# A change to a kernel

A Trainium2 kernel in raw Bass. Each change is traced through the code before it is run; then its result is given, and at the end why.

## The inputs

From the reference program:

~~~python
D_MODEL = 1024
BATCH = 1
SEQ = 256
DEPTH = 2
N_MEM = 256
EPS = 1e-6
NEG_INF = -1e30
MOBA_HEADS = 8
MOBA_HEAD_DIM = 64
MOBA_WIDTH = MOBA_HEADS * MOBA_HEAD_DIM
MOBA_BLOCK = 256
MOBA_TOPK = 3
MOBA_Q_CHUNK = 32
ROPE_THETA = 10000.0
SSM_WIDTH = 512
SSM_GROUP = 16
SSM_GROUPS = SSM_WIDTH // SSM_GROUP
SSM_STATE = 64
DT_MIN = 1e-3
DT_MAX = 1e-1
GDN_HEADS = 4
GDN_HEAD_DIM = 128
GDN_WIDTH = GDN_HEADS * GDN_HEAD_DIM
GDN_CONV = 4
GDN_CHUNK = 64
XA_HEADS = 4
XA_HEAD_DIM = 128
XA_WIDTH = XA_HEADS * XA_HEAD_DIM
D_FF = 2816
N_EXPERTS = 8
TOP_K = 2
N_DENSE = (DEPTH + 1) // 2
N_MOE = DEPTH // 2
N_BRANCH = 3
IN_SIZES = (MOBA_WIDTH, MOBA_WIDTH, MOBA_WIDTH,
            SSM_WIDTH,
            GDN_WIDTH, GDN_WIDTH, GDN_WIDTH,
            GDN_HEADS, GDN_HEADS,
            GDN_WIDTH,
            D_MODEL, D_MODEL, D_MODEL)
D_IN = 3 * MOBA_WIDTH + SSM_WIDTH + 4 * GDN_WIDTH + 2 * GDN_HEADS + N_BRANCH * D_MODEL
~~~

The reference program's inputs, by name, type and shape:

~~~text
x: float32 [1, 256, 1024]
mem: float32 [1, 256, 1024]
positions: int32 [1, 256]
norm_mix: float32 [2, 1024]
w_in: float32 [2, 1024, 7176]
ssm_a_re: float32 [2, 32, 64]
ssm_a_im: float32 [2, 32, 64]
ssm_log_dt: float32 [2, 32]
ssm_b_re: float32 [2, 32, 64, 16]
ssm_b_im: float32 [2, 32, 64, 16]
ssm_c_re: float32 [2, 32, 16, 64]
ssm_c_im: float32 [2, 32, 16, 64]
ssm_d: float32 [2, 512]
ssm_w_glu: float32 [2, 512, 2048]
gdn_conv: float32 [2, 4, 1536]
gdn_a_log: float32 [2, 4]
gdn_dt_bias: float32 [2, 4]
gdn_norm: float32 [2, 128]
w_up_moba: float32 [2, 512, 1024]
w_up_gdn: float32 [2, 512, 1024]
w_out: float32 [2, 1024, 1024]
norm_xa: float32 [2, 1024]
norm_mem: float32 [2, 1024]
xa_wq: float32 [2, 1024, 512]
xa_wk: float32 [2, 1024, 512]
xa_wv: float32 [2, 1024, 512]
xa_wo: float32 [2, 512, 1024]
norm_ffn: float32 [2, 1024]
ffn_w_gate: float32 [1, 1024, 2816]
ffn_w_up: float32 [1, 1024, 2816]
ffn_w_down: float32 [1, 2816, 1024]
moe_w_router: float32 [1, 1024, 8]
moe_w_gate: float32 [1, 8, 1024, 2816]
moe_w_up: float32 [1, 8, 1024, 2816]
moe_w_down: float32 [1, 8, 2816, 1024]
norm_final: float32 [1024]
~~~

## The kernel

This version passes the check below. Parts that the changes do not touch are left out, as marked.

~~~python
import math
from contextlib import ExitStack
import concourse.bass as bass
from concourse import mybir
def hybrid_trunk(nc: bass.Bass, x_d, mem_d, positions_d, norm_mix_d, w_in_d, a_re_d, a_im_d, log_dt_d,
                 b_re_d, b_im_d, c_re_d, c_im_d, ssm_d_d, w_glu_d, conv_d, a_log_d, dt_bias_d,
                 gdn_norm_d, w_up_moba_d, w_up_gdn_d, w_out_d, norm_xa_d, norm_mem_d, wq_d, wk_d, wv_d,
                 wo_d, norm_ffn_d, ffn_gate_d, ffn_up_d, ffn_down_d, router_d, moe_gate_d, moe_up_d,
                 moe_down_d, norm_final_d, out_d):
    F32 = mybir.dt.float32
    I32 = mybir.dt.int32
    ALU = mybir.AluOpType
# ... lines 13 to 15 left out
    SEQ, D = x_d.shape[1], x_d.shape[2]
    DEPTH = w_in_d.shape[0]
    NT = SEQ // P
    KD = D // P
    W = w_up_moba_d.shape[1]
    KW = W // P
    EPS = 1e-6
    NEG = -1e30
    MH, MD = 8, 64
# ... lines 25 to 28 left out
    NQ = 4
    D_FF = ffn_gate_d.shape[2]
    FC = 256
# ... lines 32 to 49 left out
    HS = 128
    def in_cols(l, c0):
        return [(w_in_d[l].rearrange("(k p) n -> p k n", p=P)[:, :, c0:c0 + 512], 0, 512)]
    def half_width(w, l):
        return [(w[l].rearrange("(k p) n -> p k n", p=P), 0, D)]
    def glu_cols(l, n):
        v = w_glu_d[l].rearrange("(k p) (s n) -> s p k n", p=P, s=2)
        return [(v[s, :, :, n * 512:(n + 1) * 512], s * 512, D) for s in range(2)]
# ... lines 58 to 68 left out
    U_GLU, U_UPM, U_WK, U_WV, U_UPG, U_OUT, U_WQ, U_WO = 14, 16, 17, 18, 19, 20, 22, 23
# ... lines 70 to 91 left out
    with ctx:
# ... lines 93 to 114 left out
        ring = sb("ring", [P, NSLOT * SLOT])
        x = sb("x", [P, NT, D])
# ... lines 117 to 127 left out
        gates = sb("gates", [P, NT, 3 * D])
# ... lines 129 to 134 left out
        h_tok = gates[:, :, :].rearrange("p t n -> p (t n)")[:, 2 * D:4 * D].rearrange("p (t n) -> p t n", t=NT)
        gain_out = ring[:, NPIECE * PIECE:NPIECE * PIECE + D]
# ... lines 137 to 149 left out
        before = sb("before", [P, P])
# ... lines 151 to 186 left out
        rstd_diag = gates[:, 1, 2 * D:2 * D + SEQ].rearrange("p (t n) -> p t n", t=NT)
# ... lines 188 to 197 left out
        ang, turns = spare_half(0, 0)[:, 0:NQ * HS], spare_half(0, 0)[:, NQ * HS:2 * NQ * HS]
# ... lines 199 to 241 left out
        xkT = gates[:, 0, 0:D].rearrange("p (h n) -> p h n", h=XH)
        x_v = gates[:, 0, D:2 * D].rearrange("p (m n) -> p m n", m=NT)
# ... lines 244 to 266 left out
        y_e = rf.take(D)
        HG_AT = 6656
        assert rf.at <= HG_AT
        h_e = phase[:, HG_AT:HG_AT + D]
        row_buf = [ring[:, NPIECE * PIECE + D:NPIECE * PIECE + 2 * D], h_e]
# ... lines 272 to 274 left out
        h_rows_d = nc.dram_tensor("h_rows_d", (NE * SEQ, D), F32, kind="Internal").ap()
        y_rows_d = nc.dram_tensor("y_rows_d", ((NE - 1) * P + 1, D), F32, kind="Internal").ap()
        MIX = 4
        assert MIX * 2 * GRP <= 6 * NT * W + 2 * D
# ... lines 279 to 286 left out
        fx_e = [over("fx_e0", [P, 2, KD, P], phase_at + 4 * op_at),
                over("fx_e1", [P, 2, KD, P], qk_at + 4 * (6 * NT * W + 4 * D))]
# ... lines 289 to 292 left out
        assert 4 * HGRP <= 6 * NT * W + 2 * D and end_at + 2 * HGRP <= PH
# ... lines 294 to 297 left out
        KBEG_AT, VBETA_AT, KDEC_AT, EROW_AT = (12 * SEQ + (1 + i) * NT * GH * GD for i in range(4))
        g_r = [over("g_hi", [P, KW, SEQ], phase_at + 4 * KBEG_AT), over("g_lo", [P, KW, SEQ], phase_at + 4 * KDEC_AT)]
        merged_r = [over("merged_hi", [P, KD, SEQ], hT_at)[:, :, :], over("merged_lo", [P, KD, SEQ], phase_at + 4 * EROW_AT)[:, :, :]]
        up_tmp = [phase[:, VBETA_AT + t * 512:VBETA_AT + (t + 1) * 512] for t in range(NT)]
# ... lines 302 to 325 left out
        x_r = [over("xo_hi", [P, XH, SEQ], phase_at), over("xo_lo", [P, XH, SEQ], qk_at + 4 * (6 * NT * W + 3 * D))]
        wo_even = over("wo_even", [P, 4 * GRP], qk_at)
        wo_mem = over("wo_mem", [P, 2 * GRP], hT_at + 4 * KD * SEQ)
        wo_gate = over("wo_gate", [P, GRP], qk_at + 4 * (6 * NT * W + 4 * D))
# ... lines 330 to 341 left out
        gain_bc = gates[:, :, :].rearrange("p t n -> p (t n)")[:, 5 * D:6 * D]
# ... lines 343 to 348 left out
        split_hi, split_lo, split_used = sem("split_hi"), sem("split_lo"), sem("split_used")
# ... lines 350 to 364 left out
        b_bar_ready, pad_ready, pad_ps, bct_ready = sem("b_bar_ready"), sem("pad_ready"), sem("pad_ps"), sem("bct_ready")
        bu_ready, bu_read, h_rot, y_read = sem("bu_ready"), sem("bu_read"), sem("h_rot"), sem("y_read")
        gel_in, gel_t, y_ready = sem("gel_in"), sem("gel_t"), sem("y_ready")
        mtr_ps, mtr_ready = sem("mtr_ps"), sem("mtr_ready")
        ms_ready, ms_neg, ms_exp, ms_norm, ms_tr, ms_pT, ms_o = (
            sem(n) for n in ("ms_ready", "ms_neg", "ms_exp", "ms_norm", "ms_tr", "ms_pT", "ms_o"))
        up_ps, up_used = sem("up_ps"), sem("up_used")
        glu_ps, glu_th, glu_used = sem("glu_ps"), sem("glu_th"), sem("glu_used")
        cv_tap, cv_pre, cv_th, cv_ready, cv_sq, cv_ss, cv_rs, kq_ready = (
            sem(n) for n in ("cv_tap", "cv_pre", "cv_th", "cv_ready", "cv_sq", "cv_ss", "cv_rs", "kq_ready"))
        g_z, gate_tanh, g_ln, g_step, gc_ps, gc_sb, g_bexp, g_diag, row_ps = (
            sem(n) for n in ("g_z", "gate_tanh", "g_ln", "g_step", "gc_ps", "gc_sb", "g_bexp", "g_diag", "row_ps"))
        dec_in, dec_ready, kv_ps, kv_evac, kk_ps, a_ready, qk_ready = (
            sem(n) for n in ("dec_in", "dec_ready", "kv_ps", "kv_evac", "kk_ps", "a_ready", "qk_ready"))
        xz_init, m_ready, w_ps, w_evac, xz_ps, xz_ready = (
            sem(n) for n in ("xz_init", "m_ready", "w_ps", "w_evac", "xz_ps", "xz_ready"))
        uw_in, uw_ps, w_done, qd_ready = (sem(n) for n in ("uw_in", "uw_ps", "w_done", "qd_ready"))
        vn_ps, vn_ready, o_ps, su_ps, s_ready, o_evac = (
            sem(n) for n in ("vn_ps", "vn_ready", "o_ps", "su_ps", "s_ready", "o_evac"))
        diag_ready, row_rstd_ps = sem("diag_ready"), sem("row_rstd_ps")
        og_ss, og_rs, og_ready, og_ps = sem("og_ss"), sem("og_rs"), sem("og_ready"), sem("og_ps")
        x_hi, x_lo = sem("x_hi"), sem("x_lo")
        mg_ready, mg_ps, wo_ps, wo_used = sem("mg_ready"), sem("mg_ps"), sem("wo_ps"), sem("wo_used")
        memn_ready, xk_ps, xk_sb = sem("memn_ready"), sem("xk_ps"), sem("xk_sb")
        xs_ps, xs_neg, xs_exp, xs_norm, xs_tr, xs_pT, xs_o = (
            sem(n) for n in ("xs_ps", "xs_neg", "xs_exp", "xs_norm", "xs_tr", "xs_pT", "xs_o"))
        xo_ps, xo_used = sem("xo_ps"), sem("xo_used")
        rl_ps, rl_d, rl_e, comb_ready = (sem(n) for n in ("rl_ps", "rl_d", "rl_e", "comb_ready"))
        gain_in, h_gain, place_ready = (sem(n) for n in ("gain_in", "h_gain", "place_ready"))
        matrix_ready, he_ps, sm_ps, sm_ready, ye_ready, sc_ps, sc_used = (
            sem(n) for n in ("matrix_ready", "he_ps", "sm_ps", "sm_ready", "ye_ready", "sc_ps",
                             "sc_used"))
        gu_th, gu_a, act_ready, act_tr, actT_ready, y_added = (
# ... lines 398 to 403 stand in the diff
            if j < U_GLU:
                return fill_ready, NFILL * l + 2 * (j - U_Q) + 2
            return {U_UPM: (up_ps, 8 * l + 4), U_GLU: (glu_ps, 4 * l + 2), U_GLU + 1: (glu_ps, 4 * l + 4),
                    U_UPG: (up_ps, 8 * l + 8), U_OUT: (wo_ps, 4 * l + 2), U_OUT + 1: (wo_ps, 4 * l + 4),
                    U_WK: (xk_ps, 6 * l + 2), U_WV: (xk_ps, 6 * l + 4), U_WQ: (xk_ps, 6 * l + 6),
                    U_WO: (xo_ps, 4 * l + 4)}[j]
        def slot(j):
            return ring[:, (j % NSLOT) * SLOT:(j % NSLOT) * SLOT + SLOT]
        def experts_before(l):
            return sum(experts(m) for m in range(l))
        SPLIT_UNITS = [U_LATE + i for i in range(NLATE)] + [U_GLU, U_GLU + 1, U_UPM, U_UPG, U_OUT, U_OUT + 1, U_WO]
        FIRST_SPLIT = {j: 4 * i for i, j in enumerate(SPLIT_UNITS)}
        FIRST_SPLIT.update({U_Q: -8, U_Q + 1: -4})
        UNIT_SPLITS = 4 * len(SPLIT_UNITS)
        NFILL = 2 * (U_GLU - U_Q)
        F_LATE = 2 * (U_LATE - U_Q)
        F_CONV = 2 * (U_CONV - U_Q)
        NEVAC = NFILL - 4
        def unit_splits(l):
            return 6 * NCH * experts_before(l) + (UNIT_SPLITS + 8) * l
        def splits_before(l):
            return unit_splits(l) + UNIT_SPLITS
        X_H, X_M, X_G, X_MG, X_XO, XS = 0, 2, 6, 6 + NT, 10 + NT, 10 + NT + XH
        X_E = -2
        def xs_base(l):
            return (XS + 2) * l
        def gu_at(c, i):
            return i if isinstance(c, int) and c == 0 else c * 6 + (i - 2)
        def down_at(c, i):
            return 6 * NCH - 2 + i if isinstance(c, int) and c == NCH - 1 else c * 6 + (8 + i)
        def gu_buf(c, i):
            return i + 2 if isinstance(c, int) and c == 0 else i
        def down_buf(c, i):
# ... lines 437 to 500 left out
        def bank_turn(n, c, up):
            return n * (2 * NFULL + 1) + 2 * c + up
# ... lines 503 to 511 left out
        def _(sp):
            x_v_ = x_d[0].rearrange("(t p) n -> p t n", p=P)
            sp.dma_start(x[:, :, :], x_v_).then_inc(x_in, 16)
            def load(pieces, l, j):
                for src, at, width in pieces:
                    n = src.shape[2]
                    dst = slot(j)[:, 0:4096].rearrange("p (k w) -> p k w", w=width)[:, :, at:at + n]
                    sp.dma_start(dst, src).then_inc(slot_full[j % NSLOT], 16)
            def layer_units(l):
                for j, pieces in enumerate(mixer_units(l)):
# ... lines 522 to 528 left out
            def dense_chunks(l):
                gate, up, down = (w[l // 2] for w in (ffn_gate_d, ffn_up_d, ffn_down_d))
                gate = gate.rearrange("(k p) (c f) -> c p k f", p=P, f=FC)
                up = up.rearrange("(k p) (c f) -> c p k f", p=P, f=FC)
                down = down.rearrange("(c k p) n -> c p k n", p=P, k=FC // P)
                first = splits_before(l)
                def gate_up(c, s):
                    gu = ring[:, s * SLOT:s * SLOT + 4096].rearrange("p (k b f) -> p k b f", b=2, f=FC)
                    sp.dma_start(gu[:, :, 0, :], gate[c]).then_inc(slot_full[s], 16)
                    sp.dma_start(gu[:, :, 1, :], up[c]).then_inc(slot_full[s], 16)
                def down_(c, s):
                    sp.dma_start(ring[:, s * SLOT + 4096:(s + 1) * SLOT].rearrange("p (k n) -> p k n", n=D),
# ... lines 541 to 565 left out
            def expert_pieces(l):
                gate, up, down = (w[l // 2] for w in (moe_gate_d, moe_up_d, moe_down_d))
                gate = gate.rearrange("e (k p) f -> e p k f", p=P)
                up = up.rearrange("e (k p) f -> e p k f", p=P)
# ... lines 570 to 578 left out
                def load_down(e, n, c):
                    s, to = place_for("d", n, c)
                    k0, k1 = c * FW // P, min((c + 1) * FW, D_FF) // P
                    sp.dma_start(to[:, 0:(k1 - k0) * D].rearrange("p (k n) -> p k n", n=D),
                                 down[e][:, k0:k1, :]).then_inc(piece_full[s], 16)
                def one_pass(p):
                    for e in range(NE):
                        n = p * NE + e
                        for c in range(NFULL):
                            for kind, w in (("g", gate), ("u", up)):
# ... lines 589 to 598 left out
                        sp.dma_start(both[:, :, 1, :], up[e][:, :, NFULL * FW:D_FF]).then_inc(piece_full[s], 16)
# ... lines 600 to 612 left out
        def _(pool):
# ... lines 614 to 631 left out
            for i, e in enumerate((EPS, 4.0 * EPS, 1.0)):
# ... lines 633 to 676 left out
            def angle_table(l, q):
# ... lines 678 to 684 left out
                link(nc.gpsimd.tensor_scalar(turns, ang, 1.0 / TWO_PI, MAGIC, ALU.mult, ALU.add))
                link(nc.gpsimd.tensor_scalar(turns, turns, -MAGIC, None, ALU.add))
                link(nc.gpsimd.tensor_scalar(s_half, turns, C1, None, ALU.mult))
                link(nc.gpsimd.tensor_tensor(ang, ang, s_half, ALU.subtract))
                link(nc.gpsimd.tensor_scalar(s_half, turns, C2, None, ALU.mult))
                link(nc.gpsimd.tensor_tensor(ang, ang, s_half, ALU.subtract))
                nc.gpsimd.tensor_scalar(ang, ang, PI_IN, -PI_IN, ALU.min, ALU.max).then_inc(tab_ang, 1)
            for l in range(DEPTH):
# ... lines 693 to 699 left out
                for c, w in enumerate((c_re_d, c_im_d)):
# ... lines 701 to 749 left out
        def _(act):
# ... lines 751 to 756 left out
            for i, w in enumerate((norm_mix_d, norm_xa_d, norm_mem_d, norm_ffn_d)):
# ... lines 758 to 765 left out
            def squares(src, t, scratch, sums):
                nc.scalar.activation(scratch[:, :, :].rearrange("p k n -> p (k n)")[:, t * D:(t + 1) * D],
                                     src[:, t, :], ACT.Square, accum_out=sums[:, t:t + 1]).then_inc(norm_sq, 1)
            def sum_squares(src, n, scratch=None, sums=ss, out=rstd, tiles=range(NT)):
                for t in tiles:
                    squares(src, t, h_tok if scratch is None else scratch, sums)
                act.wait_ge(norm_sq, NT * (n + 1))
                link(nc.scalar.activation(sums, sums, ACT.Ln, scale=1.0 / D, bias=eps_col[:, 0:1]))
# ... lines 774 to 796 left out
            def unit_split_hi(l, j, groups):
                for i in groups:
# ... lines 799 to 809 left out
                    if j == U_OUT + 1:
                        act.wait_ge(split_used, unit_splits(l) + FIRST_SPLIT[U_UPG] + 4)
# ... lines 812 to 875 left out
            for l in range(DEPTH):
# ... lines 877 to 911 left out
                def late_out(n_):
                    for t in range(NT):
                        f = F_LATE + 2 * n_ + t
                        act.wait_ge(fill_ready, NFILL * l + f + 1)
                        src = B[2 * (n_ % 2) + t][:, :]
                        if n_ < 2:
                            nc.scalar.activation((v_tok, z_tok)[n_][:, t, :], src, ACT.Copy,
# ... lines 919 to 923 left out
                        nc.scalar.activation(gates[:, t, g * 512:(g + 1) * 512], src, ACT.Tanh,
# ... lines 925 to 975 left out
                    if s < 2:
                        unit_split_hi(l, U_GLU + 1, [2 + s])
                    if s >= 3 and s % 2 == 1:
                        moba_oT((s - 3) // 2)
                def keys_copy(b):
                    act.wait_ge(xk_ps, 6 * l + b + 1)
                    nc.scalar.activation(xkT[:, 2 * b:2 * b + 2, :], B[3 if b else 2][:, :].rearrange("p (c n) -> p c n", n=SEQ),
                                         ACT.Copy).then_inc(xk_sb, 1)
                def values_copy(b):
                    act.wait_ge(xk_ps, 6 * l + 2 + b + 1)
                    nc.scalar.activation(x_v[:, b, :], B[2 + b][:, :], ACT.Copy).then_inc(xk_sb, 1)
                def first_taps(js):
                    for j in js:
                        nc.scalar.activation(cv[:, j, :], raw[:, j, 0:SEQ], ACT.Copy,
                                             scale=p_conv[:, 48 * l + j:48 * l + j + 1]).then_inc(cv_tap, 1)
                def conv_tanh(i):
                    act.wait_ge(cv_pre, 3 * l + i + 1)
                    nc.scalar.activation(silu_tmp[i], cv[:, 4 * i:4 * i + 4, :].rearrange("p c n -> p (c n)"), ACT.Tanh,
                                         scale=0.5).then_inc(cv_th, 1)
                act.wait_ge(ms_ready, MH * (l + 1))
                act.wait_ge(ws_evac, 8 * (l + 1))
                first_taps(range(8))
                act.wait_ge(split_used, unit_splits(l) + FIRST_SPLIT[U_UPM])
                for k in range(KD):
                    nc.scalar.activation(memnT[:, k, :], memT[:, k, :], ACT.Copy,
                                         scale=gain_mem[:, l * KD + k:l * KD + k + 1]).then_inc(memn_ready, 1)
                act.wait_ge(g_z, l + 1)
                nc.scalar.activation(ealog, small_bc[:, l, 0, :], ACT.Exp)
                link(nc.scalar.activation(gate_e, gate_e, ACT.Exp, scale=-1.0))
                nc.scalar.activation(gate_e, gate_e, ACT.Ln, bias=eps_col[:, 2:3]).then_inc(g_ln, 1)
                nc.scalar.activation(beta.rearrange("p (t h) -> p t h", t=NT),
                                     ab.rearrange("p (t c h) -> p t c h", t=NT, c=2)[:, :, 1, :],
                                     ACT.Tanh, scale=0.5).then_inc(gate_tanh, 1)
# ... lines 1009 to 1019 stand in the diff
                    r_ = rq[i]
                    last = nc.scalar.activation(r_, B[4 + i][:, :], ACT.Ln, bias=eps_col[:, 1:2])
                link(last)
                for i in (2, 3, 0, 1):
                    r_ = rq[i]
                    nc.scalar.activation(r_, r_, ACT.Exp, scale=-0.5).then_inc(cv_rs, 1)
                act.wait_ge(gc_sb, l + 1)
                nc.scalar.activation(bexp, gcum, ACT.Exp).then_inc(g_bexp, 1)
                act.wait_ge(dec_in, NT * (l + 1))
                for t in range(NT):
                    nc.scalar.activation(dec[:, t], Dcl[:, t], ACT.Exp, scale=-1.0).then_inc(dec_ready, 1)
                for t in range(NT):
                    nc.scalar.activation(e_row[:, t], B[t][:, :].rearrange("p (h n) -> p h n", h=GH),
                                         ACT.Exp).then_inc(dec_ready, 1)
                    nc.scalar.activation(decT[:, t], DTm[:, t], ACT.Exp).then_inc(dec_ready, 1)
                conv_tanh(2)
                for t in range(NT):
                    act.wait_ge(kv_ps, 4 * l + t + 1)
                    nc.scalar.activation(k_tok[:, t], B[4 + t][:, :].rearrange("p (h n) -> p h n", h=GH),
                                         ACT.Copy).then_inc(kv_evac, 1)
                keys_copy(1)
                act.wait_ge(row_ps, NT * (l + 1))
                nc.scalar.activation(gdiag.rearrange("p t h n -> p (t h n)"),
                                     z_tok[:, :, :].rearrange("p t n -> p (t n)"), ACT.Tanh,
                                     scale=0.5).then_inc(gate_tanh, 1)
                for k in range(6):
                    for t in range(NT) if k > 0 else ():
                        n = (6 * l + k) * NT + t
                        act.wait_ge(w_ps, n + 1)
                        nc.scalar.activation(W_lvl[:, t], B[t][:, 0:GH * GL].rearrange("p (h n) -> p h n", h=GH),
                                             ACT.Copy).then_inc(w_evac, 1)
                    if k == 0:
                        act.wait_ge(w_ps, (6 * l + 1) * NT)
                    if k in (0, 2, 4):
                        unit_split_hi(l, U_UPG, [k // 2])
                unit_split_hi(l, U_UPG, [3])
# ... lines 1056 to 1074 left out
                for t in range(NT):
# ... lines 1076 to 1079 left out
                    nc.scalar.activation(g_r[HI][:, :, t * P:(t + 1) * P], B[4 + t][:, :].rearrange("p (k n) -> p k n", n=P),
# ... lines 1081 to 1089 left out
                if l % 2 == 1:
                    act.dma_start(gain_bc, norm_ffn_d[l:l + 1, :].to_broadcast([P, D])).then_inc(gain_in, 16)
# ... lines 1092 to 1125 left out
                if l == DEPTH - 1:
                    act.dma_start(gain_out, norm_final_d.rearrange("(a n) -> a n", a=1).to_broadcast([P, D])).then_inc(gain_in, 16)
# ... lines 1128 to 1262 left out
        def _(dve):
# ... lines 1264 to 1269 left out
            def reduce_angle(a, tmp):
                link(V.tensor_scalar(tmp, a, 1.0 / TWO_PI, MAGIC, ALU.mult, ALU.add))
                link(V.tensor_scalar(tmp, tmp, -MAGIC, None, ALU.add))
                link(V.scalar_tensor_tensor(a, tmp, -C1, a, ALU.mult, ALU.add))
                link(V.scalar_tensor_tensor(a, tmp, -C2, a, ALU.mult, ALU.add))
# ... lines 1275 to 1337 left out
            for l in range(DEPTH):
# ... lines 1339 to 1396 left out
                for f in range(4):
                    c, t = f // 2, f % 2
                    dve.wait_ge(fill_ready, NFILL * l + f + 1)
                    src = B[t][:, :].rearrange("p (h c n) -> p h c n", c=2, n=MD // 2)
# ... lines 1401 to 1403 left out
                    tmp = s5_h[f % 2].rearrange("p a b n -> p (a b n)")[:, 0:512].rearrange("p (h c n) -> p h c n", c=2, n=MD // 2)
                    r_ = rstd[:, t:t + 1]
                    for i in range(2):
                        V.scalar_tensor_tensor(dst[:, :, i, :], src[:, :, i, :], r_, cs, ALU.mult, ALU.mult)
                    V.scalar_tensor_tensor(tmp[:, :, 0, :], src[:, :, 1, :], r_, sn, ALU.mult, ALU.mult)
                    link(V.scalar_tensor_tensor(tmp[:, :, 1, :], src[:, :, 0, :], r_, sn, ALU.mult, ALU.mult))
                    V.tensor_tensor(dst[:, :, 0, :], dst[:, :, 0, :], tmp[:, :, 0, :], ALU.subtract)
                    V.tensor_tensor(dst[:, :, 1, :], dst[:, :, 1, :], tmp[:, :, 1, :], ALU.add).then_inc(rope_done, 1)
# ... lines 1412 to 1518 left out
                def glu_branch(i):
# ... lines 1520 to 1523 left out
                    g = gates[:, t, D + n_ * 512:D + (n_ + 1) * 512]
# ... lines 1525 to 1551 left out
                def taps(w, js):
                    for j in js:
                        if w == 1:
                            dve.wait_ge(cv_tap, 12 * l + j + 1)
                        k = 48 * l + 12 * w + j
                        last = V.scalar_tensor_tensor(cv[:, j, :], raw[:, j, w:w + SEQ], p_conv[:, k:k + 1],
                                                      cv[:, j, :], ALU.mult, ALU.add)
                        if w == 3 and j % 4 == 3:
                            last.then_inc(cv_pre, 1)
                    if w < 3:
                        link(last)
                def moba_branch(i):
                    n_, t = i // 2, i % 2
                    dve.wait_ge(up_ps, 8 * l + i + 1)
                    V.scalar_tensor_tensor(gl_tmp[t], gates[:, t, n_ * 512:(n_ + 1) * 512], 1.0, B[i % 2][:, :],
                                           ALU.add, ALU.mult).then_inc(up_used, 1)
                    dve.wait_ge(up_used, 8 * l + i + 1)
                    m = merged[:, t, n_ * 512:(n_ + 1) * 512]
                    link(V.tensor_tensor(m, m, gl_tmp[t], ALU.add))
                def decay_steps():
                    dve.wait_ge(g_ln, l + 1)
                    link(V.scalar_tensor_tensor(gate_z, gate_z, 0.0, gate_e, ALU.max, ALU.add))
                    for t in range(NT):
                        last = V.scalar_tensor_tensor(gstep.rearrange("p (t h) -> p t h", t=NT)[:, t, :], z4[:, t, :],
                                                      -1.0, ealog, ALU.mult, ALU.mult)
                    last.then_inc(g_step, 1)
                    dve.wait_ge(gate_tanh, 2 * l + 1)
                    V.tensor_scalar(beta, beta, 0.5, 0.5, ALU.mult, ALU.add)
                def silu(i):
                    dve.wait_ge(cv_th, 3 * l + i + 1)
                    c4 = cv[:, 4 * i:4 * i + 4, :].rearrange("p c n -> p (c n)")
                    V.scalar_tensor_tensor(c4, silu_tmp[i], 1.0, c4, ALU.add, ALU.mult).then_inc(cv_ready, 1)
# ... lines 1584 to 1593 stand in the diff
                dve.wait_ge(gc_sb, l + 1)
                gc3 = gcum.rearrange("p (t h) -> p t h", t=NT)
                be3 = beta.rearrange("p (t h) -> p t h", t=NT)
                bx3 = bexp.rearrange("p (t h) -> p t h", t=NT)
                for t in range(NT):
                    V.tensor_tensor(gdiag[:, t], ident[:, :].unsqueeze(1).to_broadcast([P, GH, P]),
                                    gc3[:, t, :].unsqueeze(2).to_broadcast([P, GH, P]), ALU.mult).then_inc(g_diag, 1)
                for w in range(1, 4):
                    taps(w, range(8, 12))
                for t in range(NT):
                    dve.wait_ge(row_ps, NT * l + t + 1)
                    for b in range(2):
                        r_ = slice(b * GL, (b + 1) * GL)
                        last = V.tensor_tensor(DTm[r_, t], B[t][r_, :].rearrange("p (h n) -> p h n", h=GH)[:, :, r_],
                                               gc3[r_, t, :].unsqueeze(2).to_broadcast([GL, GH, GL]), ALU.subtract)
                    link(last)
                    link(V.tensor_scalar(Dcl[:, t], DTm[:, t], 0.0, None, ALU.max))
                    V.tensor_scalar(DTm[:, t], DTm[:, t], 0.0, None, ALU.min).then_inc(dec_in, 1)
                for n, i in enumerate((2, 3, 0, 1)):
                    dve.wait_ge(cv_rs, 4 * l + n + 1)
                    r_ = rq[i]
                    c2 = cv[:, 2 * i:2 * i + 2, :].rearrange("p c n -> p (c n)")
                    V.scalar_tensor_tensor(c2, r_, GD ** -0.5 if i < 2 else 1.0, c2, ALU.mult, ALU.mult).then_inc(kq_ready, 1)
                silu(2)
                def per_token(s3, t):
                    return s3[:, t, :].unsqueeze(2).to_broadcast([P, GH, GD])
                def heads(v):
                    return v.rearrange("p t h n -> p (t h) n")
                be2 = beta.unsqueeze(2).to_broadcast([P, NT * GH, GL])
                dve.wait_ge(g_bexp, l + 1)
                link(V.tensor_tensor(bexp, bexp, beta, ALU.mult))
                dve.wait_ge(kk_ps, 2 * l + 1)
# ... lines 1626 to 1658 left out
                for k in range(6):
# ... lines 1660 to 1672 left out
                    if k in (1, 3, 5):
                        unit_split_lo(l, U_UPG, [k // 2])
# ... lines 1675 to 1677 left out
                unit_split_lo(l, U_UPG, [3])
# ... lines 1679 to 1683 left out
                    V.tensor_reduce(gate_z[:, hs], sq_buf[:, hs], AX.X, ALU.add).then_inc(og_ss, 1)
                def normed(t):
                    dve.wait_ge(og_rs, NT * l + t + 1)
                    for h in range(GH):
                        j = t * GH + h
                        last = V.scalar_tensor_tensor(o_tok[:, t, h, :], o_tok[:, t, h, :], gate_z[:, j:j + 1], gz[:, j, :],
                                                      ALU.mult, ALU.mult)
                    last.then_inc(og_ready, 1)
                for c in range(NCHUNK):
                    n, t, off = NCHUNK * l + c, c // 2, (c % 2) * GL
                    rows_ = slice(off, off + GL)
                    dve.wait_ge(vn_ps, n + 1)
                    V.tensor_copy(vn[rows_], B[c % 2][rows_, :].rearrange("p (h n) -> p h n", h=GH)).then_inc(vn_ready, 1)
                    if c < NCHUNK - 1:
                        new, old = state[:, (c + 1) % 2], state[:, c % 2]
                        if c > 0:
                            eg = e_row[:, t, :, off + GL - 1].unsqueeze(2).to_broadcast([P, GH, GD])
                            dve.wait_ge(s_ready, n - l)
                            link(V.tensor_tensor(new, old, eg, ALU.mult))
                        dve.wait_ge(su_ps, (NCHUNK - 1) * l + c + 1)
                        su = B[7][:, :].rearrange("p (h n) -> p h n", h=GH)
                        (V.tensor_tensor(new, new, su, ALU.add) if c > 0 else V.tensor_copy(new, su)).then_inc(s_ready, 1)
                    if c == 2:
                        square_sums(0)
                def turned_rest(t):
                    dve.wait_ge(x_hi, xs_base(l) + X_G + t + 1)
                    at = slice(t * P, (t + 1) * P)
                    V.tensor_tensor(g_r[LO][:, :, at], B[4 + t][:, :].rearrange("p (k n) -> p k n", n=P),
                                    g_r[HI][:, :, at].bitcast(F32), ALU.subtract).then_inc(x_lo, 1)
                normed(0)
                square_sums(1)
                turned_rest(0)
# ... lines 1716 to 1725 stand in the diff
                    m = merged[:, t, n_ * 512:(n_ + 1) * 512]
                    last = V.tensor_tensor(m, m, tmp, ALU.add)
                    if i < 2:
                        unit_split_lo(l, U_OUT, [2 + i])
                last.then_inc(mg_ready, 1)
                for b in range(4):
                    dve.wait_ge(x_hi, xs_base(l) + X_MG + b + 1)
                    V.tensor_tensor(merged_r[LO][:, 2 * b:2 * b + 2, :], B[4 + b][:, :].rearrange("p (c n) -> p c n", n=SEQ),
                                    merged_r[HI][:, 2 * b:2 * b + 2, :].bitcast(F32), ALU.subtract).then_inc(x_lo, 1)
                unit_split_lo(l, U_OUT + 1, range(2))
                for i in range(4):
                    n_, t = i // 2, i % 2
                    if i == 1:
                        unit_split_lo(l, U_OUT + 1, range(2, 4))
                    dve.wait_ge(wo_ps, 4 * l + i + 1)
                    xs = x[:, t, n_ * 512:(n_ + 1) * 512]
                    V.scalar_tensor_tensor(xs, B[i % 2][:, :], 0.5, xs, ALU.mult, ALU.add).then_inc(wo_used, 1)
                dve.wait_ge(norm_ss, 2 + 3 * l + 1)
                V.tensor_scalar(x_scale, rstd, XD ** -0.5, None, ALU.mult)
                link(V.tensor_scalar(x_neg, rstd, -XD ** -0.5, None, ALU.mult))
                def xa_max(h):
                    o = slice(NT * h, NT * (h + 1))
                    dve.wait_ge(xs_ps, XH * l + h + 1)
                    link(V.tensor_reduce(x_mx[:, o], B[X_BANK[h]][:, :].rearrange("p (t n) -> p t n", t=NT), AX.X, ALU.max))
                    V.tensor_tensor(x_nm[:, o], x_mx[:, o], x_neg, ALU.mult).then_inc(xs_neg, 1)
                def xa_norm(h):
                    o = NT * h
                    dve.wait_ge(xs_exp, XH * l + h + 1)
                    link(V.reciprocal(x_rs[:, o:o + NT], x_rs[:, o:o + NT]))
                    for t in range(NT):
                        last = V.tensor_scalar(xp[h][:, t, :], xp[h][:, t, :], x_rs[:, o + t:o + t + 1], None, ALU.mult)
                    last.then_inc(xs_norm, 1)
# ... lines 1758 to 2021 left out
        def _(pe):
# ... lines 2023 to 2054 left out
            def features_out(l, j, src, banks, ready, norms=None):
                arrived(l, j)
                w = slot(j)[:, 0:4096].rearrange("p (k w) -> p k w", w=512)
                for m in range(4):
                    for k in range(KD):
                        if norms is not None and m == 0 and k % 2 == 0:
                            pe.wait_ge(hT_ready, norms + k // 2 + 1)
                        last = mm(B[banks[m // 2]][:, (m % 2) * SEQ:(m % 2 + 1) * SEQ],
                                  w[:, k, m * P:(m + 1) * P], src[:, k, :], start=k == 0, stop=k == KD - 1)
                    if m % 2 == 1:
                        last.then_inc(ready, 1)
            def tokens_out(bank, src, t, w, kt, n0):
                for k in range(kt):
                    last = mm(B[bank][:, :], src[:, k, t * P:(t + 1) * P], w[:, k, n0:n0 + 512],
                              start=k == 0, stop=k == kt - 1)
                return last
            def split_out(l, j, bank, src, t, n0, width, first, last_pass, src_ready=None):
                per_group = GRP // width
                for k in range(4 * per_group):
                    m = FIRST_SPLIT[j] + k // per_group
                    if first and k % per_group == 0:
                        pe.wait_ge(split_lo, unit_splits(l) + m + 1)
                    if src_ready is not None:
                        pe.wait_ge(x_lo, src_ready(k))
                    at = (k % per_group) * width + n0
                    hi, lo = (v[:, at:at + 512] for v in (unit_hi(l, m), unit_lo(j, k // per_group)))
                    a = [src[v][:, k, t * P:(t + 1) * P] for v in (HI, LO)]
                    mm(B[bank][:, :], a[LO], hi, start=k == 0, stop=False)
                    freed = mm(B[bank][:, :], a[HI], hi, start=False, stop=False)
                    if last_pass and k % per_group == per_group - 1:
                        freed.then_inc(split_used, 1)
                    last = mm(B[bank][:, :], a[HI], lo, start=False, stop=k == 4 * per_group - 1)
                return last
            for l in range(DEPTH):
# ... lines 2089 to 2117 left out
                def fill(f):
# ... lines 2119 to 2128 left out
                    if f < 4 and l > 0:
                        last = split_out(l, j, t, e_r, t, 0, 512, t == 0, t == 1,
# ... lines 2131 to 2188 left out
                def s5_out(g):
# ... lines 2190 to 2198 left out
                    for c in range(2):
                        for j, r_ in enumerate(rows_):
# ... lines 2201 to 2203 left out
                    for c in range(2):
                        for j, r_ in enumerate(rows_):
# ... lines 2206 to 2256 left out
                        pe.wait_ge(ms_pT, n - 1)
                    for b in range(3):
                        last = tr(B[4 + h % 2][:, b * P:(b + 1) * P], mp_[h % 2][:, b * P:(b + 1) * P], ident[:, :])
                    last.then_inc(ms_tr, 1)
                def m_out(h):
                    n = MH * l + h
                    pe.wait_ge(ms_pT, n + 1)
                    if h >= 4 and h % 2 == 0:
                        pe.wait_ge(x_lo, xs_base(l) + X_M + h // 2 - 1)
                    ps = slice((h % 2) * MD, (h % 2 + 1) * MD)
                    o = B[6 + (h // 2) % 2]
                    pT, vh = mpT[h % 2], v_tok[:, :, h * MD:(h + 1) * MD]
                    mm(o[ps, 0:P], vh[:, 0, :], pT[:, 0:P], start=True, stop=True)
                    mm(o[ps, P:2 * P], vh[:, 0, :], pT[:, P:2 * P], start=True, stop=False)
                    mm(o[ps, P:2 * P], vh[:, 1, :], pT[:, 2 * P:3 * P], start=False, stop=True).then_inc(ms_o, 1)
                def glu_half(i, half):
                    n_, t = i // 2, i % 2
                    if half == 0:
                        if i == 0:
                            pe.wait_ge(y_ready, l + 1)
                            pe.wait_ge(fill_evac, NEVAC * l + NEVAC - 2)
                        else:
                            pe.wait_ge(glu_used, 4 * l + i)
                    last = split_out(l, U_GLU + n_, half, y_r, t, half * 512, D, t == 0 and half == 0, t == 1 and half == 1)
                    if half == 1:
                        last.then_inc(glu_ps, 1)
                for s in range(MH + 2):
                    if s < MH:
                        m_scores(s)
                    if 1 <= s <= MH:
                        glu_half((s - 1) // 2, (s - 1) % 2)
                    if 1 <= s <= MH:
# ... lines 2289 to 2299 stand in the diff
                up(U_UPM, m_r, 8 * l, lambda k: xs_base(l) + X_M + k + 1)
                def memory_keys(half, bank):
                    w = slot(U_WK)[:, 0:4096].rearrange("p (k w) -> p k w", w=512)
                    for i in range(2):
                        m = 2 * half + i
                        for k in range(KD):
                            last = mm(B[bank][:, i * SEQ:(i + 1) * SEQ], w[:, k, m * P:(m + 1) * P], memnT[:, k, :],
                                      start=k == 0, stop=k == KD - 1)
                    last.then_inc(xk_ps, 1)
                def memory_values(t, ks):
                    w = slot(U_WV)[:, 0:4096].rearrange("p (k w) -> p k w", w=512)
                    for k in ks:
                        last = mm(B[2 + t][:, :], memnT[:, k, t * P:(t + 1) * P], w[:, k, :],
                                  start=k == 0, stop=k == KD - 1)
                    if k == KD - 1:
                        last.then_inc(xk_ps, 1)
                pe.wait_ge(ms_exp, MH * (l + 1))
                pe.wait_ge(g_step, l + 1)
                mm(B[3][:, 0:NT * GH], cum_mask[:, :], gstep, start=True, stop=True).then_inc(gc_ps, 1)
                pe.wait_ge(memn_ready, KD * (l + 1))
                arrived(l, U_WK)
                memory_keys(0, 2)
                for i in range(4):
                    pe.wait_ge(cv_sq, 4 * l + i + 1)
                    mm(B[4 + i][:, :], ones[:, :], square_tmp[i], start=True, stop=True).then_inc(cv_ss, 1)
                pe.wait_ge(up_used, 8 * l + 4)
                for t in range(NT):
                    pe.wait_ge(g_diag, NT * l + t + 1)
                    mm(B[t][:, :], ones[:, :], gdiag[:, t].rearrange("p h n -> p (h n)"), start=True,
                       stop=True).then_inc(row_ps, 1)
                pe.wait_ge(gc_sb, l + 1)
                memory_keys(1, 3)
# ... lines 2332 to 2392 left out
                pe.wait_ge(qd_ready, NT * (l + 1))
                for c in range(NCHUNK):
                    n, t, off = NCHUNK * l + c, c // 2, (c % 2) * GL
                    rows_ = slice(off, off + GL)
                    S = state[:, c % 2]
                    if c > 0:
                        pe.wait_ge(s_ready, (NCHUNK - 1) * l + c)
                    for h in range(GH):
                        u = B[c % 2][rows_, h * P:(h + 1) * P]
                        last = mm(u, XZ[rows_, t, 1, h, :], vbeta[rows_, t, h, :], start=True, stop=c == 0)
                        if c > 0:
                            last = mm(u, wT[:, t, h, rows_], S[:, h, :], start=False, stop=True)
                    last.then_inc(vn_ps, 1)
                    if c < NCHUNK - 1:
                        memory_values(1, [2 + c])
                    pe.wait_ge(vn_ready, n + 1)
                    if c < NCHUNK - 1:
                        for h in range(GH):
                            last = mm(B[7][:, h * P:(h + 1) * P], kdec[rows_, t, h, :], vn[rows_, h, :], start=True, stop=True)
                        last.then_inc(su_ps, 1)
                    if c >= 2:
                        pe.wait_ge(o_evac, NCHUNK * l + c - 1)
                    for h in range(GH):
                        o = B[5 + c % 2][rows_, h * P:(h + 1) * P]
                        if c > 0:
                            mm(o, cv[:, h, t * P + off:t * P + off + GL], S[:, h, :], start=True, stop=False)
                        last = mm(o, qkT[rows_, t, h, :], vn[rows_, h, :], start=c == 0, stop=True)
                    last.then_inc(o_ps, 1)
                memory_values(1, [5])
                for t in range(NT):
                    pe.wait_ge(og_ready, NT * l + t + 1)
                    for h in range(GH):
                        last = tr(B[4 + t][:, h * P:(h + 1) * P], o_tok[:, t, h, :], ident[:, :])
# ... lines 2426 to 2433 stand in the diff
                for b in range(4):
                    for i in range(2):
                        for t in range(NT):
                            k = 2 * b + i
                            last = tr(B[4 + b][:, i * SEQ + t * P:i * SEQ + (t + 1) * P], merged[:, t, k * P:(k + 1) * P], ident[:, :])
                    last.then_inc(mg_ps, 1)
                for n_ in range(2):
                    for t in range(NT):
                        if n_ == 1:
                            pe.wait_ge(wo_used, 4 * l + t + 1)
                        split_out(l, U_OUT + n_, t, merged_r, t, 0, 512, t == 0, t == 1,
                                  (lambda k: xs_base(l) + X_MG + k // 2 + 1) if n_ == t == 0 else None).then_inc(wo_ps, 1)
                        i = 2 * n_ + t
                        if i > 0:
                            pe.wait_ge(wo_used, 4 * l + i)
                            transpose_quarter(i - 1)
                pe.wait_ge(wo_used, 4 * (l + 1))
                transpose_quarter(3)
                pe.wait_ge(xk_sb, 6 * l + 4)
                features_out(l, U_WQ, xnT, (0, 1), xk_ps, 4 * (2 + 3 * l))
                pe.wait_ge(xk_sb, 6 * l + 6)
                def x_scores(h):
                    for t in range(NT):
                        last = mm(B[X_BANK[h]][:, t * SEQ:(t + 1) * SEQ], xqT[:, h, t * P:(t + 1) * P], xkT[:, h, :],
                                  start=True, stop=True)
                    last.then_inc(xs_ps, 1)
                def x_tr(h):
                    n = XH * l + h
                    pe.wait_ge(xs_norm, n + 1)
                    if h >= 2:
                        pe.wait_ge(xs_pT, n - 1)
                    for m in range(NT):
                        for t in range(NT):
# ... lines 2467 to 2485 left out
                for i in range(4):
                    if i >= 2:
                        pe.wait_ge(xo_used, 4 * l + i - 1)
                    split_out(l, U_WO, i % 2, x_r, i % 2, (i // 2) * 512, D, i == 0, i == 3,
# ... lines 2490 to 2499 left out
                def gate_up_group(at, c, i, src, banks, tiles, bank_free=None):
                    pe.wait_ge(split_lo, at + 1)
                    w = split[gu_buf(c, i)].rearrange("p a (k n) -> p a k n", n=512)
                    for n_, (bank, (t0, t1)) in enumerate(zip(banks, tiles)):
                        if bank_free is not None:
                            bank_free(n_)
                        for k in range(2):
                            kk = 2 * i + k
                            last = split_product(bank[:, :], [src[:, a, kk, t0:t1] for a in (HI, LO)],
                                                 [w[:, a, k, :] for a in (HI, LO)], kk == 0, kk == KD - 1)
                    last.then_inc(split_used, 1)
                def down_group(at, c, i, src, banks, tiles, first, last_one):
                    pe.wait_ge(split_lo, at + 1)
                    w = split[down_buf(c, i)]
                    for t, (t0, t1) in enumerate(tiles):
                        for n_ in range(2):
                            last = split_product(banks[n_][t][:, :], [src[:, a, i, t0:t1] for a in (HI, LO)],
# ... lines 2517 to 2566 left out
                else:
# ... lines 2568 to 2614 left out
                    def bank_free(turn):
                        if turn >= 3:
                            n, r = divmod(turn - 3, 2 * NFULL + 1)
# ... lines 2618 to 2632 left out
                    def output_groups(n, c):
# ... lines 2634 to 2636 left out
                        for i in range(down_groups(c)):
                            j = group_at["d", n, c, i]
                            pe.wait_ge(split_lo, g0 + j + 1)
                            w = split_e[j % NBUF].rearrange("p a (k n) -> p a k n", n=D)
# ... lines 2641 to 2703 left out
~~~

## The check

Each version is built for the chip and then run in the instruction-level simulator with its race detector on. The run must end, and the outputs must be finite and agree with the reference within bounds. A version can fail by a data race, a semaphore race, a deadlock, NaN or inf, wrong values, a read of memory that it has not written, or a refusal by the build. The simulator fills memory that was never written with NaN and refuses most reads of bytes that still belong to an earlier tile.

## Change 1, to the kernel above

~~~diff
--- before.py
+++ after.py
@@ -398,6 +398,7 @@
             sem(n) for n in ("gu_th", "gu_a", "act_ready", "act_tr", "actT_ready", "y_added"))
         fin_ready = sem("fin_ready")
         NNORM = 3 * DEPTH + 1
+        UP_ORDER = (0, 2, 1, 3)
         def multiplied(l, j):
             if j == U_U:
                 return ws_ready, 2 * l + 2
@@ -1009,11 +1010,11 @@
                 conv_tanh(0)
                 conv_tanh(1)
                 act.wait_ge(up_ps, 8 * l + 4)
-                first_taps(range(8, 12))
                 for i in range(4):
                     act.wait_ge(cv_ready, 3 * l + i // 2 + 1)
                     nc.scalar.activation(square_tmp[i], cv[:, 2 * i:2 * i + 2, :].rearrange("p c n -> p (c n)"),
                                          ACT.Square).then_inc(cv_sq, 1)
+                first_taps(range(8, 12))
                 keys_copy(0)
                 for i in range(4):
                     act.wait_ge(cv_ss, 4 * l + i + 1)
@@ -1584,10 +1585,11 @@
                 for i in range(4):
                     if i > 0:
                         taps(i, range(8))
+                    if i == 3:
+                        silu(0)
                     moba_branch(i)
                     if i == 1:
                         decay_steps()
-                silu(0)
                 silu(1)
                 dve.wait_ge(gc_ps, l + 1)
                 V.tensor_copy(gcum, B[3][:, 0:NT * GH]).then_inc(gc_sb, 1)
@@ -1716,10 +1718,10 @@
                 normed(1)
                 turned_rest(1)
                 unit_split_lo(l, U_OUT, range(2))
-                for i in range(4):
-                    n_, t = i // 2, i % 2
+                for i, turn in enumerate(UP_ORDER):
+                    n_, t = turn // 2, turn % 2
                     dve.wait_ge(up_ps, 8 * l + 4 + i + 1)
-                    tmp = up_tmp[t]
+                    tmp = up_tmp[i % 2]
                     V.scalar_tensor_tensor(tmp, gates[:, t, 2 * D + n_ * 512:2 * D + (n_ + 1) * 512], 1.0, B[i % 2][:, :],
                                            ALU.add, ALU.mult).then_inc(up_used, 1)
                     dve.wait_ge(up_used, 8 * l + 4 + i + 1)
@@ -2289,11 +2291,12 @@
                         m_tr(s - 1)
                     if s >= 2:
                         m_out(s - 2)
-                def up(j, src, n, src_ready, turns=range(4)):
-                    for i in turns:
-                        if i >= 2:
-                            pe.wait_ge(up_used, n + i - 1)
-                        last = split_out(l, j, i % 2, src, i % 2, (i // 2) * 512, D, i == 0, i == 3,
+                def up(j, src, n, src_ready, turns=range(4), order=(0, 1, 2, 3)):
+                    for p in turns:
+                        i = order[p]
+                        if p >= 2:
+                            pe.wait_ge(up_used, n + p - 1)
+                        last = split_out(l, j, p % 2, src, i % 2, (i // 2) * 512, D, i == 0, i == 3,
                                          src_ready if i == 0 else None)
                         last.then_inc(up_ps, 1)
                 pe.wait_ge(glu_used, 4 * (l + 1))
@@ -2426,8 +2429,10 @@
                     last.then_inc(og_ps, 1)
                     if t == 0:
                         memory_values(1, [6])
+                    if t == 1:
+                        up(U_UPG, g_r, 8 * l + 4, None, [1], UP_ORDER)
                     pe.wait_ge(x_lo, xs_base(l) + X_G + t + 1)
-                    up(U_UPG, g_r, 8 * l + 4, None, range(1) if t == 0 else range(1, 4))
+                    up(U_UPG, g_r, 8 * l + 4, None, [0] if t == 0 else [2, 3], UP_ORDER)
                 memory_values(1, [7])
                 pe.wait_ge(up_used, 8 * (l + 1))
                 pe.wait_ge(mg_ready, l + 1)
~~~

### Trace

1. The hunks in order.
- Hunk 1 adds the Python tuple `UP_ORDER = (0, 2, 1, 3)`.
- Hunk 2 (ScalarE) moves `first_taps(range(8, 12))` behind the four `ACT.Square` instructions. It touches `cv[:, 8:12]`, `square_tmp`, `cv_tap`, `cv_sq`.
- Hunk 3 (VectorE) moves `silu(0)` ahead of `moba_branch(3)`. It touches `cv[:, 0:4]`, `cv_ready`, and the order against `gl_tmp[1]`, `merged` and bank 1.
- Hunk 4 (VectorE) visits the GDN up-projection quarters as 0, 2, 1, 3 with `up_tmp[i % 2]`.
- Hunk 5 (TensorE) gives `up` an `order`, with bank and `up_used` going by position `p`.
- Hunk 6 issues position 1 before the second `x_lo` wait and positions 2 and 3 after it.

2. `UP_ORDER` is set in the kernel body, outside the engine blocks, before `def _(dve)` and `def _(pe)` run. Both closures see it. It is a permutation of 0..3, so every quarter occurs once.

3. Moved taps on ScalarE: can a consumer now wait in a ring? `taps(1, range(8, 12))` on VectorE waits `cv_tap >= 12*l + j + 1`, so 12l+9 to 12l+12. Those counts are still made in order, 8 through 11.
- The squares in front need `cv_ready` 3l+1 and 3l+2, made by `silu(0)` and `silu(1)`. VectorE issues both before it reaches `gc_ps` or the late taps.
- `silu(0)` and `silu(1)` need `cv_th` 3l+1 and 3l+2, from `conv_tanh(0)` and `conv_tanh(1)`. Both stand ahead of the `up_ps` wait on ScalarE.
- These need `cv_pre` 3l+1 and 3l+2, counted inside `taps(3, range(8))`.
The chain has no way back to `first_taps(8..11)`.

4. Bytes of the moved taps: they read `raw[:, j, 0:SEQ]` and write `cv[:, j, :]` for j = 8..11. The wait `act.wait_ge(up_ps, 8 * l + 4)` still precedes them. If `square_tmp` shared bytes with `raw[8:12]`, the late taps 1 to 3 would already have read squares in the old order. If it shared `cv[8:12]`, the old order's squares would have destroyed the first taps. So swapping the two brings no overlap between them.

5. `silu(0)` at i = 3. The code first runs `taps(3, range(8))`, whose j = 3 and j = 7 instructions carry `cv_pre`. `silu(0)` then waits for `cv_th`, raised by the tanh that read `cv[:, 0:4]`. Thus the tap result has landed and the tanh's read is over before `cv[:, 0:4]` is overwritten. `conv_tanh(1)` may still be reading, but it reads `cv[:, 4:8]`, which are different bytes.

6. Does VectorE, waiting for `cv_th`, hold up the tensor queue in a cycle? At that point `moba_branch(0..2)` have run, giving `up_used` 8l+3. MoBA position 3 needs only `up_used` n+2 with n = 8l, so TensorE can produce `up_ps` 8l+4. ScalarE needs that count only after both tanhs. `moba_branch(3)` follows with its wait satisfied, so there is no cycle.

7. The earlier `cv_ready` removes an implied order. Formerly `cv_ready` 3l+1 came after `moba_branch(3)`. Now squares 0 and 1 may run beside it, because both sides ask only for `up_ps` 8l+4.
- `moba_branch(3)` writes `gl_tmp[1]` and `merged`, and reads `gates` and bank 1.
- The squares write `square_tmp[0]` and `[1]` and read `cv[:, 0:4]`.
- Does `square_tmp` share bytes with `gl_tmp[1]`? Both placements are among the lines left out, so this remains unsettled and supports no fault. An overlap with the sources of the MoBA matmuls would be covered by the `up_ps` wait.
- Squares 0 and 1 beside `silu(1)` already occurred in the old order. Squares 2 and 3 wait `cv_ready` 3l+2, made after `moba_branch(3)` in the VectorE queue.

8. The norm matmuls can start earlier too. `mm(B[4 + i]...)` follows `cv_sq`, while `moba_branch(3)` reads bank 1, so the banks differ. Banks 0 and 1 are rewritten by the row matmuls only after `pe.wait_ge(up_used, 8 * l + 4)`. Key banks 2 and 3 are unaffected. That closes the PSUM collision question there.

9. GDN positions by hand, n = 8l+4.

| p | quarter | token tile | columns | bank | `up_used` wait |
|---|---|---|---|---|---|
| 0 | 0 | 0 | 0 | 0 | none |
| 1 | 2 | 0 | 512 | 1 | none |
| 2 | 1 | 1 | 0 | 0 | 8l+5 |
| 3 | 3 | 1 | 512 | 1 | 8l+6 |

VectorE position i takes `turn // 2` and `turn % 2`, reads `B[i % 2]` and waits `up_ps` 8l+4+i+1. Columns, tiles and banks all agree. `last_pass` is `i == 3`, still the last position, so `split_used` rises after every earlier read of those groups. `first` is `i == 0`, still first, so the `split_lo` waits cover the rest.

10. MoBA calls with the default order, where p equals i, so its matmuls and counts are as before.

11. Position 1 runs before the wait for X_G+2: are its operands ready? It reads `g_r` tile 0. At t = 0 TensorE has already waited `x_lo >= xs_base(l) + X_G + 1`, raised by `turned_rest(0)`. That subtraction itself waited for the HI copy's `x_hi`. Positions 2 and 3, on tile 1, stay behind `X_G + 2`. Bank 1 last held `vn` of c = 3, and `pe.wait_ge(vn_ready, n + 1)` covered that read before.

12. Does position 1 ahead of that wait stall the producer? Its transposes for t = 1 and `og_ps` are issued first, and `up([1])` has no `up_used` wait because p < 2. So `turned_rest(1)` can complete and VectorE reaches its loop. Positions 2 and 3 then get 8l+5 and 8l+6 from VectorE positions 0 and 1. The bodies of the `U_OUT` splits between are left out, but the counts they could wait on keep their total and place.

13. `up_tmp`: the index is 0, 1, 0, 1, as before. Had it stayed `up_tmp[t]` it would run 0, 0, 1, 1, rewriting a buffer right behind its reader. Each add waits `up_used` for its own product, which settles the read after write. The Trainium skill's VectorE page says a same-engine read-after-write needs this semaphore, and it is kept.

14. Gates overlap: `gain_bc` is flat 5D:6D, which is `gates[:, 1, 2D:3D]`. Tile 1 is read at positions 2 and 3, and its last read is still position 3. Tile 0's last read moved from position 2 to position 1, which is earlier. A waiter on either old count stays safe.

15. The printed waits close the order change and the tap change. The riskiest new access is the write of `square_tmp[0..1]` beside `moba_branch(3)`. `up_ps` 8l+4 closes it for the matmul sources, while the `gl_tmp` placement is unseen. For the new early matmul, `pe.wait_ge(x_lo, xs_base(l) + X_G + t + 1)` at t = 0 is the closing line. The forecast is a pass, with a data race in step 7 as the chief residual risk.

Verdict before the run: it passes the check (chance of passing: 79 in 100).

### Result

The version passed the check. It also gave the right result on a Trainium2 chip.

## Why change 1 passed

A near version failed with a data race:

~~~text
RaceCondition: Single-core race (core 0)
WRITE(ring) without proper synchronization with prior op READ(ring_r_60) which is PE instruction #1020, but this WRITE is only synchronized with PE instructions through #1009.
Prior Instruction I-10018 :  PE Matmult out=[dt.float32@bank1_set:[[512, 128], [1, 512]]] in=[dt.float32r@ring_r_60_set+16896:[[18432, 128], [1, 512]], dt.float32r@m_hi_63_set+896:[[1024, 128], [1, 128]]] start_tensor_calc=False stop_tensor_calc=False tile_size=(128, 128) tile_position=(0, 0)  update:S[split_used]++1
[cut]
~~~

From that version to this one:

~~~diff
--- before.py
+++ after.py
@@ -1010,9 +1010,9 @@
                 conv_tanh(0)
                 conv_tanh(1)
+                act.wait_ge(up_ps, 8 * l + 4)
                 for i in range(4):
                     act.wait_ge(cv_ready, 3 * l + i // 2 + 1)
                     nc.scalar.activation(square_tmp[i], cv[:, 2 * i:2 * i + 2, :].rearrange("p c n -> p (c n)"),
                                          ACT.Square).then_inc(cv_sq, 1)
-                act.wait_ge(up_ps, 8 * l + 4)
                 first_taps(range(8, 12))
                 keys_copy(0)
~~~

The weakest place is the pair of `ACT.Square` writes into `square_tmp[0]` and `square_tmp[1]`. Before the change, `silu(0)` stood behind `moba_branch(3)`, so `cv_ready` 3l+1 also implied `up_ps` 8l+4. Now `silu(0)` follows only `moba_branch(2)`, and `cv_ready` 3l+1 carries no more than `up_ps` 8l+3. The line that keeps order is `act.wait_ge(up_ps, 8 * l + 4)`, still ahead of the squares.

The near version put that wait behind them. Its message names a read by PE #1020: bank1, `m_hi_63_set+896`, `split_used`++1. With `KW` = 4 and `SEQ` = 256, 896 = 3·256 + 128, so k = 3, token tile 1: the HI·hi product of MoBA position 3. The writer was ordered only through #1009, which fits the end of position 2 if 12 matmuls make a position.

The message names the writer's buffer, `ring`, not its instruction. Likely it is square 0 or 1, since squares 2 and 3 wait for `cv_ready` 3l+2, behind `moba_branch(3)`.

The rule is the message's: a write must be ordered after the earlier read. `up_ps` sits on the position's last matmul, and the Trainium skill's TensorE page says matmuls complete in program order, so the wait covers #1020.

The trace in hindsight. The forecast was right. Step 7 decided it: it saw that the earlier `cv_ready` removed an implied order, and that "the `up_ps` wait" covers an overlap with the matmul sources. The near version shows such an overlap exists, in `ring`. Step 7's doubt about `gl_tmp[1]` rested on left-out placements; the simulator run reported no race there, and the chip's right result does not by itself prove order. Step 12 rested on left-out `unit_split_lo` bodies; the run ended, which settles the deadlock doubt for that run. Step 14 follows each tile's last read only: quarter 1's read of `gates` moved from position 1 to position 2, a later count, which it does not examine; the simulator reported no race there either.

To carry over. When a producer is moved earlier on its queue, list what its semaphore used to imply about instructions it formerly followed, and check that each consumer writing reused memory keeps an explicit wait for those readers, as `act.wait_ge(up_ps, 8 * l + 4)` does here.
